# A change to a kernel

A Trainium2 kernel in raw Bass. Each change is traced through the code before it is run; then its result is given, and at the end why.

## The inputs

From the reference program:

~~~python
D_MODEL = 1024
BATCH = 1
SEQ = 512
DEPTH = 2
DEC_BATCH = 8
DEC_SEQ = 8
PAST_LEN = 4096
PAGE_SIZE = 128
N_EVEN = (DEPTH + 1) // 2
N_ODD = DEPTH // 2
HALF = D_MODEL // 2
MLSTM_HEADS = 4
MLSTM_HD = HALF // MLSTM_HEADS
RWKV_HD = 64
RWKV_HEADS = HALF // RWKV_HD
RWKV_W_LORA = 64
RWKV_A_LORA = 64
RWKV_G_LORA = 128
GLA_HEADS = 4
GLA_DK = HALF // 2 // GLA_HEADS
GLA_DV = HALF // GLA_HEADS
GLA_QK = GLA_HEADS * GLA_DK
GLA_GATE_RANK = 16
GLA_TAU = 16.0
S5_CH = HALF
S5_GROUP = 16
S5_GROUPS = S5_CH // S5_GROUP
S5_P = 64
D_FF = ((8 * D_MODEL // 3 + 255) // 256) * 256
CONV_W = 3
CHUNK = 64
EPS = 1e-6
RWKV_LN_EPS = 64e-5
M_INIT = -1e30
MLSTM_COLS = 4 * HALF + 2 * MLSTM_HEADS
RWKV_COLS = 3 * HALF + RWKV_W_LORA + RWKV_A_LORA + RWKV_G_LORA
EVEN_COLS = MLSTM_COLS + RWKV_COLS
GLA_COLS = 2 * GLA_QK + 2 * HALF + GLA_GATE_RANK
ODD_COLS = GLA_COLS + S5_CH
kernel_name = 'hybrid_mlstm_rwkv7_gla_s5_step'
~~~

The reference program's inputs, by name, type and shape:

~~~text
x_prompt: float32 [1, 512, 1024]
x_sample: float32 [8, 8, 1024]
state_mlstm_C: float32 [1, 8, 4, 128, 128]
state_mlstm_n: float32 [1, 8, 4, 128]
state_mlstm_m: float32 [1, 8, 4]
state_rwkv_S: float32 [1, 8, 8, 64, 64]
state_rwkv_shift: float32 [1, 8, 1792]
state_gla_S: float32 [1, 8, 4, 64, 128]
state_s5_re: float32 [1, 8, 32, 64]
state_s5_im: float32 [1, 8, 32, 64]
state_ffn_conv: float32 [2, 8, 2, 5632]
norm_mix: float32 [2, 1024]
norm_ffn: float32 [2, 1024]
norm_final: float32 [1024]
e_w_in: float32 [1, 1024, 3848]
e_b_if: float32 [1, 8]
e_mu: float32 [1, 1792]
e_w0: float32 [1, 512]
e_w_up: float32 [1, 64, 512]
e_a0: float32 [1, 512]
e_a_up: float32 [1, 64, 512]
e_g_up: float32 [1, 128, 512]
e_k_k: float32 [1, 512]
e_k_a: float32 [1, 512]
e_r_k: float32 [1, 512]
e_ln_m_g: float32 [1, 512]
e_ln_r_g: float32 [1, 512]
e_ln_r_b: float32 [1, 512]
e_w_out: float32 [1, 1024, 1024]
o_w_in: float32 [1, 1024, 2064]
o_a_up: float32 [1, 16, 256]
o_a_b: float32 [1, 256]
o_ln_g: float32 [1, 512]
o_lam_re: float32 [1, 32, 64]
o_lam_im: float32 [1, 32, 64]
o_log_step: float32 [1, 32]
o_b_re: float32 [1, 32, 64, 16]
o_b_im: float32 [1, 32, 64, 16]
o_c_re: float32 [1, 32, 16, 64]
o_c_im: float32 [1, 32, 16, 64]
o_d: float32 [1, 512]
o_w_glu: float32 [1, 512, 512]
o_w_out: float32 [1, 1024, 1024]
f_w_up: float32 [2, 1024, 5632]
f_conv_w: float32 [2, 3, 5632]
f_conv_b: float32 [2, 5632]
f_w_down: float32 [2, 2816, 1024]
~~~

## The kernel

This version passes the check below. Parts that the changes do not touch are left out, as marked.

~~~python
from contextlib import ExitStack
import numpy as np
import concourse.bass as bass
from concourse import mybir
from concourse.alu_op_type import AluOpType as ALU
F32 = mybir.dt.float32
ACT = mybir.ActivationFunctionType
AX = mybir.AxisListType
P = 128
D_MODEL, SEQ, DEC_BATCH, DEC_SEQ = 1024, 512, 8, 8
HALF = D_MODEL // 2
NSAMP = DEC_BATCH * DEC_SEQ
T = SEQ + NSAMP
TH = T // 2
KT = D_MODEL // P
D_FF = ((8 * D_MODEL // 3 + 255) // 256) * 256
FT = D_FF // P
NSEQ = 1 + DEC_BATCH
MH, MHD = 4, 128
RP, RHD = 4, 64
GH, GDK, GDV = 4, 64, 128
L = 128
LR = 64
NCH = SEQ // L
NCR = SEQ // LR
# ... lines 26 to 44 left out
CHUNK0 = {}
# ... lines 46 to 48 left out
    CHUNK0[_name] = _u
# ... lines 50 to 53 left out
AHEAD = FT - KT
USE = {}
# ... lines 56 to 58 left out
    USE[_name] = _u
# ... lines 60 to 91 left out
    s, tt = i[:, None], i[None]
# ... lines 93 to 114 left out
class Chain:
    def __init__(self, eng, sem):
        self.eng, self.sem, self.n, self.i, self.per = eng, sem, 0, None, 0
    def __call__(self, ins):
        ins.then_inc(self.sem, 1)
# ... lines 120 to 124 left out
    def loop(self, i, per, first=0):
        self.i, self.per, self.start = i, per, self.n
        self.n -= per * first
        self.first = first
    def end_loop(self, times):
        assert self.n + self.per * self.first - self.start == self.per, (self.n - self.start, self.per)
        self.n = self.start + self.per * times
        self.i = None
def program(nc, d, o):
    ctx = ExitStack()
    with ctx:
        def sb(name, *shape):
            return ctx.enter_context(nc.sbuf_tensor(name, list(shape), F32))
        def both(name, *shape):
            with nc.sbuf_tensor(name + "_r", list(shape), mybir.dt.float32r) as rounded:
                pass
            return sb(name, *shape), rounded
# ... lines 142 to 150 left out
        S = Sems()
        xT = sb("xT", P, KT, T)
        hT, hT_r = both("hT", P, KT, T)
        w_ring = sb("w_ring", P, 2, KT * P)
        dual, dual_r = both("dual", P, 5632)
# ... lines 156 to 162 stand in the diff
        R_EARLY, R_LATE = (0, FT * T), (15896, FT * T)
        with nc.sbuf_tensor("arena_r0", [P, R_EARLY[1]], mybir.dt.float32r) as arena_r0:
            with nc.sbuf_tensor("gap", [P, R_LATE[0] - R_EARLY[1]], F32):
                with nc.sbuf_tensor("arena_r1", [P, R_LATE[1]], mybir.dt.float32r) as arena_r1:
                    pass
        arena = sb("arena", P, NA)
# ... lines 169 to 173 left out
        def at(off, *shape, mem=None):
            n = int(np.prod(shape))
            assert off + n <= NA, (off, n)
            v = (arena if mem is None else mem)[:, off:off + n]
            if len(shape) == 1:
                return v
            names = [f"a{i}" for i in range(len(shape))]
            return v.rearrange(f"p ({' '.join(names)}) -> p {' '.join(names)}", **dict(zip(names[1:], shape[1:])))
# ... lines 182 to 195 left out
        def tt(eng, out, a, b, op):
            return eng.tensor_tensor(out, a, b, op)
        def stt(out, a, s, b, op0, op1):
            return nc.vector.scalar_tensor_tensor(out=out, in0=a, scalar=s, in1=b, op0=op0, op1=op1)
# ... lines 200 to 219 left out
        r_f, r_i, r_B, r_m, r_a, r_s, r_w, r_e = (rows[0:4, k, :] for k in range(8))
# ... lines 221 to 241 left out
        DUAL, ARENA = 0, 1
        def on(where, off, *shape):
            if where == DUAL:
                return at(off, *shape, mem=dual_r)
            r, base = (arena_r0, R_EARLY[0]) if off < R_LATE[0] else (arena_r1, R_LATE[0])
            assert off - base + int(np.prod(shape)) <= R_LATE[1]
            return at(off - base, *shape, mem=r)
        w_hi, w_lo = (on(DUAL, o, 2, KT * P) for o in (0, 2 * KT * P))
# ... lines 250 to 254 left out
        for name_, off in (("e_out", 4608), ("ffn0", 15896), ("o_in", 22848), ("o_out", 4608), ("ffn1", 15896)):
            H_HI[name_] = [on(ARENA, off + T * k, T) for k in range(KT)]
# ... lines 257 to 266 left out
        PF = at(X0 + 1536, 2, 4, 64)
# ... lines 268 to 270 left out
        Sr = at(W4 + 932, 4, 64)
        QT = at(W4 + 676, 4, 64)
        Gs = at(9216, 2, 4, 320)
# ... lines 274 to 280 stand in the diff
        act_hi = on(ARENA, 15896, FT, T)
        block = ctx.enter_context(nc.Block())
        WL = [S("w_landed0"), S("w_landed1")]
        FREE = [S("psum_free0"), S("psum_free1")]
        def all_free(eng, name, n):
            for s in range(2):
                eng.wait_ge(FREE[s], (USE[name] + n) // 2 + 1)
# ... lines 288 to 290 left out
        wad = at(10048, KT, GRANK)
# ... lines 292 to 332 left out
        UC, US = (at(17408 + 2048 * k, SG, NBP) for k in range(2))
# ... lines 334 to 341 left out
        def odd_sp(sp, stream, out):
            sp.wait_ge(S("proj_done"), USE["down0"] + 8)
# ... lines 344 to 353 left out
            sp.wait_ge(S("proj_done"), USE["o_in"] + O_TILES)
# ... lines 355 to 385 left out
            stream("o_out")
            sp.wait_ge(S("proj_done"), USE["ffn1"])
            sp.wait_ge(S("out_written"), 16 * 7)
# ... lines 389 to 396 stand in the diff
        FSPLIT = 11
        def input_matrices(E, chain, cs, tmp, done, k0, k1):
            n, tmp = cs.stop - cs.start, tmp[:, :, cs]
            for k in range(k0, k1):
                s = BL - 1 - k
                new, nsw = FZ[:, :, s, cs], fsw[:, k % 2, :, cs]
                if k == 0:
                    x, sw, r, i = BC4[:, 0, :, cs], BC4[:, 1, :, cs], wr, wis
                else:
                    x, sw, r, i = FZ[:, :, s + 1, cs], fsw[:, (k + 1) % 2, :, cs], lr, lis
# ... lines 407 to 436 left out
        def odd_pool(pool, chain):
            pool.wait_ge(S("s5_lam"), 1)
            pool.wait_ge(S("s5_bx_in"), 48)
            pool.wait_ge(S("proj_done"), USE["o_in"] + O_TILES)
# ... lines 441 to 446 left out
        def odd_pe(pe, norm, project, head_norm):
# ... lines 448 to 465 left out
            for c in range(NCH + 1):
                n, c0 = (L, L * c) if c < NCH else (NSAMP, SEQ)
# ... lines 468 to 571 left out
        def odd_act(act, A, chain, norm, evac, head_norm, split_h):
# ... lines 573 to 575 left out
            A(halves(adown), PP[2][0:GRANK, :, 0:TH], ACT.Copy).then_inc(S("ad_copied"), 1)
# ... lines 577 to 580 left out
            for t in range(2):
                chain(A(BC[:, t, :], BC[:, t, :], ACT.Exp, scale=-1.0))
                A(BC[:, t, :], BC[:, t, :], ACT.Ln, bias=1.0).then_inc(S("gl_sp"), 1)
# ... lines 584 to 610 left out
            for c in range(NCH + 1):
                n, c0 = (L, L * c) if c < NCH else (NSAMP, SEQ)
                act.wait_ge(S("gl_tok"), c + 1)
                A(vt[0:n].rearrange("p a b -> p (a b)"), bank(4)[0:n, :], ACT.Copy)
                A(kgt[0:n].rearrange("p a b -> p (a b)"), bank(5)[0:n, 0:256], ACT.Copy).then_inc(S("gl_tokc"), 1)
# ... lines 616 to 625 left out
            for b in range(8):
                act.wait_ge(S("s5_ft"), b + 1)
                A(FZT[:, 4 * b:4 * b + 4, :].rearrange("p a b -> p (a b)"), bank(b % 2), ACT.Copy).then_inc(
                    S("s5_ftc"), 1)
            for b in range(8):
                act.wait_ge(S("s5_k"), b + 1)
                A(Kb[:, 4 * b:4 * b + 4, :].rearrange("p a b -> p (a b)"), bank(2 + b % 2)[0:SC, :],
                  ACT.Copy).then_inc(S("s5_kc"), 1)
            act.wait_ge(S("M_in"), 16 * BL)
            for b in range(8):
                act.wait_ge(S("s5_z"), b + 1)
                A(ZZ[:, 0, 4 * b:4 * b + 4, :].rearrange("p a b -> p (a b)"), bank(4 + b % 2)[:, 0:4 * NB],
                  ACT.Copy).then_inc(S("s5_zc"), 1)
            for e, (b, (g0, g1)) in enumerate(zip(Y_BANKS, Y_GROUPS)):
                act.wait_ge(S("s5_y"), e + 1)
                A(Yb[:, g0:g1, :].rearrange("p a b -> p (a b)"), bank(b)[:, 0:(g1 - g0) * NB],
                  ACT.Copy).then_inc(S("s5_yc"), 1)
# ... lines 643 to 649 left out
        def odd_dve(dve, V, chain, norm_split, residual, head_norm, split_h):
# ... lines 651 to 675 left out
            def diffs(k):
# ... lines 677 to 681 left out
                tt(V, high, bh, ref, ALU.subtract).then_inc(S("gl_d"), 1)
# ... lines 683 to 693 left out
            for out, shift in ((t_s, 0.0), (t_c, np.pi / 2)):
# ... lines 695 to 700 left out
                ins = V.tensor_scalar(out, out, -3.1415925, None, ALU.max)
                if shift:
                    ins.then_inc(S("s5_ab"), 1)
# ... lines 704 to 763 left out
            dve.wait_ge(S("proj_done"), USE["o_in"] + O_TILES)
# ... lines 765 to 812 left out
            cs = slice(0, FSPLIT)
# ... lines 814 to 821 left out
            while n < NBP:
                c0, s0, c1, s1 = UC[:, :, 0:n], US[:, :, 0:n], UC[:, :, n:2 * n], US[:, :, n:2 * n]
# ... lines 824 to 871 left out
        def _(sp):
            def stream(name):
                c0 = CHUNK0[name]
                if name in RUNS:
                    t0, n = RUNS[name]
                    with sp.Fori(0, (n - 2) // 2) as i:
                        for s in range(2):
                            sp.wait_ge(S("w_split"), 2 * i + (c0 + s + 1))
                            sp.dma_start(w_ring[:, s, :], d["w"][bass.ds(2 * i + (t0 + 2 + s), 1)].rearrange(
                                "a p n -> p (a n)")).then_inc(WL[s], 16)
                    done = c0 + n
                else:
                    l = int(name[4:])
                    def load(e, i):
                        tile, j = e // 3, e % 3
                        k0, nk = DCH[j]
                        if i is None:
                            sp.wait_ge(S("w_split"), c0 + e - 1)
                            src = d["w_down"][8 * l + tile, :, k0 * P:(k0 + nk) * P]
                        else:
                            sp.wait_ge(S("w_split"), 6 * i + (c0 + e - 1))
                            src = d["w_down"][bass.ds(2 * i + (8 * l + tile), 1), :, k0 * P:(k0 + nk) * P].rearrange(
                                "a p n -> p (a n)")
                        sp.dma_start(w_ring[:, e % 2, 0:nk * P], src).then_inc(WL[e % 2], 16)
# ... lines 896 to 904 left out
                for s in range(2):
                    sp.wait_ge(S("w_split"), done + s - 1)
                    if nxt in RUNS:
                        sp.dma_start(w_ring[:, s, :], d["w"][RUNS[nxt][0] + s]).then_inc(WL[s], 16)
                    else:
                        k0, nk = DCH[s]
                        sp.dma_start(w_ring[:, s, 0:nk * P], d["w_down"][8 * int(nxt[4:]), :, k0 * P:(k0 + nk) * P]
                                     ).then_inc(WL[s], 16)
            nout = [0]
            def out(name, src):
                nout[0] += 16
                sp.dma_start(o[name], src).then_inc(S("out_written"), 16)
# ... lines 917 to 922 left out
            for s in range(2):
                sp.dma_start(w_ring[:, s, :], d["w"][s]).then_inc(WL[s], 16)
# ... lines 925 to 928 left out
            sp.dma_start(convp[:], d["convp"]).then_inc(S("e_small_in"), 16)
            stream("e_in")
            sp.wait_ge(S("proj_done"), E_TILES)
            sp.dma_start(Csf, d["C"]).then_inc(S("C_in"), 16)
            for s in range(2):
                sp.wait_ge(S(f"ext_free{s}"), 1 + 7)
# ... lines 935 to 944 left out
            sp.wait_ge(S("rk_st"), NCR + 1)
# ... lines 946 to 948 left out
            stream("e_out")
            sp.wait_ge(S("sS_written"), 16)
            sp.wait_ge(S("proj_done"), USE["ffn0"])
# ... lines 952 to 959 stand in the diff
                sp.wait_ge(S(n), 16)
            sp.wait_ge(S("out_written"), nout[0])
        @block.gpsimd
        def _(pool):
            G = nc.gpsimd
            chain = Chain(pool, S("pool_chain"))
            def split(w, hi, lo, sem):
                one = (bc(ones[:, 0:w.shape[1]], 2, w.shape[2]) if len(w.shape) == 3
                       else ones[:, 0:1].to_broadcast(list(w.shape)))
                chain(tt(G, hi, w, one, ALU.mult))
                tt(G, lo, w, hi, ALU.subtract).then_inc(sem, 1)
            def chunk(s, n=KT * P):
                split(w_ring[:, s, 0:n], w_hi[:, s, 0:n], w_lo[:, s, 0:n], S("w_split"))
            def project(name, first=0):
                with pool.Fori(first, RUNS[name][1] // 2) as i:
                    chain.loop(i, 2, first)
                    for s in range(2):
                        pool.wait_ge(WL[s], 16 * i + 16 * (CHUNK0[name] // 2 + 1))
# ... lines 978 to 985 stand in the diff
                        tile, j = e // 3, e % 3
                        pool.wait_ge(WL[e % 2], 48 * i + 16 * (CHUNK0[f"down{l}"] // 2 + e // 2 + 1))
                        if j == 1:
                            pool.wait_ge(S("proj_done"), 2 * i + (USE[f"down{l}"] + tile))
                        else:
                            pool.wait_ge(S("chunk_used"), 4 * i + (16 * l + 2 * tile + (j == 2) + 1))
                        chunk(e % 2, DCH[j][1] * P)
                    chain.end_loop(4)
# ... lines 994 to 997 left out
            for s in range(2):
                pool.wait_ge(WL[s], 16)
                chunk(s)
            project("e_in", 1)
            for p in range(RP):
                a, cum, em = (prep[:, k, p % 2, :] for k in (1, 2, 4))
                pool.wait_ge(S("rw_exp"), p + 1)
                pool.wait_ge(S("rw_k"), p + 1)
                tt(G, BK[:, p, 0, :], BK[:, p, 0, :], em, ALU.mult)
                tt(G, BK[:, p, 1, :], a, em, ALU.mult)
# ... lines 1008 to 1014 stand in the diff
            split(wad, wad_hi, wad_lo, S("small_split"))
            project("o_in")
# ... lines 1017 to 1023 stand in the diff
            def norm(n):
                for k in range(KT):
                    pe.wait_ge(S("sq_ready"), 8 * n + k + 1)
                    for a in range(2):
                        last = mm(PP[3][:, a, 0:TH], ones, sq[:, k % 2, a * TH:(a + 1) * TH], k == 0, k == KT - 1)
                    last.then_inc(S("sq_used"), 1)
            def project(name):
                n = RUNS[name][1]
                for s in range(2):
                    pe.wait_ge(S("w_split"), CHUNK0[name] + s + 1)
                    pe.wait_ge(FREE[s], USE[name] // 2 + 1)
                    for k in range(KT):
                        if s == 0:
                            pe.wait_ge(S("h_lo"), 8 * SPLIT[name] + k + 1)
                        c = slice(k * P, (k + 1) * P)
                        for a in range(2):
                            h = slice(a * TH, (a + 1) * TH)
                            last = mm3(PP[s][:, a, 0:TH], w_hi[:, s, c], w_lo[:, s, c],
                                       H_HI[name][k][:, h], hT_r[:, k, h], k == 0, k == KT - 1)
                    last.then_inc(S("proj_done"), 1)
                with pe.Fori(1, n // 2) as i:
                    for s in range(2):
                        pe.wait_ge(S("w_split"), 2 * i + (CHUNK0[name] + s + 1))
                        pe.wait_ge(FREE[s], i + (USE[name] // 2 + 1))
                        for a in range(2):
                            h = slice(a * TH, (a + 1) * TH)
                            for k in range(KT):
                                c = slice(k * P, (k + 1) * P)
                                last = mm3(PP[s][:, a, 0:TH], w_hi[:, s, c], w_lo[:, s, c],
                                           H_HI[name][k][:, h], hT_r[:, k, h], k == 0, k == KT - 1)
                        last.then_inc(S("proj_done"), 1)
            def down(l):
                c0 = CHUNK0[f"down{l}"]
                with pe.Fori(0, 4) as i:
                    for s in range(2):
                        pe.wait_ge(FREE[s], i + (USE[f"down{l}"] // 2 + 1))
                        for j, (k0, nk) in enumerate(DCH):
                            c = (3 * s + j) % 2
                            pe.wait_ge(S("w_split"), 6 * i + (c0 + 3 * s + j + 1))
                            pe.wait_ge(S("act_lo"), FT * l + (AHEAD if k0 + nk <= AHEAD else FT if k0 + nk == FT
                                                              else k0 + nk))
                            for a in range(2):
                                h = slice(a * TH, (a + 1) * TH)
                                for k in range(k0, k0 + nk):
                                    b = slice((k - k0) * P, (k - k0 + 1) * P)
                                    last = mm3(PP[s][:, a, 0:TH], w_hi[:, c, b], w_lo[:, c, b],
                                               act_hi[:, (k + KT) % FT, h], act_lo[:, k, h], k == 0,
                                               k == FT - 1)
                            last.then_inc(S("proj_done" if j == 2 else "chunk_used"), 1)
            def head_norm(nm, src, sqs, avg, mean=True):
                if mean:
                    for h in range(4):
                        pe.wait_ge(S("hn_src"), HN[nm] + h + 1)
                        for a in range(2):
                            last = mm(PP[h][:, a, 0:TH], avg, src[:, h, a * TH:(a + 1) * TH])
                        last.then_inc(S("hn_mean"), 1)
                for h in range(4):
                    pe.wait_ge(S("hn_sq"), HN[nm] + h + 1)
                    for a in range(2):
                        last = mm(PP[h][:, a, 0:TH], avg, sqs[:, h, a * TH:(a + 1) * TH])
# ... lines 1084 to 1090 stand in the diff
                    if h >= 2:
                        pe.wait_ge(S("ml_qh"), h - 1)
                    for a in range(2):
                        last = mm(PP[h % 2][:, a, 0:TH], sel[:, h, :], r_s[:, a * TH:(a + 1) * TH])
                    last.then_inc(S("ml_bcast"), 1)
                for h in range(MH):
                    mm(bank(4)[:, 12 * h:12 * h + 12], sel[:, h, :], r_dec[:, 0:12])
# ... lines 1098 to 1104 stand in the diff
                    cols = slice(c0, c0 + n)
                    if c:
                        pe.wait_ge(S("ml_att"), c)
                    for h in range(MH):
                        mm(bank(0)[0:n, h * n:(h + 1) * n], zm[:, 4 + h, cols], zm[:, h, cols])
                    for h in range(MH):
# ... lines 1111 to 1115 left out
                    for h in range(MH):
                        nc.tensor.transpose(bank(2)[0:n, h * P:(h + 1) * P], zm[:, 8 + h, cols], ident)
                    for h in range(MH):
# ... lines 1119 to 1125 left out
                    for h in range(MH):
# ... lines 1127 to 1138 left out
                        last = mm(den, col4(h, P), qn[:, h, 0:n], False, h == MH - 1)
                    last.then_inc(S("ml_nd"), 1)
                    if c < NCH:
                        for h in range(MH):
# ... lines 1143 to 1153 left out
                            last.then_inc(S("ml_supd"), 1)
                pe.wait_ge(S("ml_den"), 1)
                pe.wait_ge(S("ml_sst"), 11)
# ... lines 1157 to 1163 stand in the diff
                    pe.wait_ge(S("rw_kksq"), p + 1)
                    for a in range(2):
                        last = mm(PP[0][64:72, a, 0:TH], col8(p), AR[:, p, 1, a * TH:(a + 1) * TH], p == 0,
# ... lines 1167 to 1242 left out
                def seq_r1(c):
                    g = c % 2
                    pe.wait_ge(S("rk_tokc"), 2 * c + 2)
                    pe.wait_ge(S("rk_st"), c + 1 if c < NCR else NCR + 1)
                    if c == NCR:
                        pe.wait_ge(S("rS_in"), 16)
                        pe.wait_ge(S("rk_uc"), c)
                        for p in range(RP):
                            for r in rows2():
                                for j in range(8):
# ... lines 1253 to 1259 stand in the diff
                    for p in range(RP):
                        for r in rows2():
                            out = bank(5)[r, 64 * p:64 * p + 64]
                            if c < NCR:
# ... lines 1264 to 1267 left out
                    last.then_inc(S("rk_r1"), 1)
                def seq_u(c):
                    pe.wait_ge(S("rk_r1c"), c + 1 if c < NCR else NCR + 2)
                    for q in range(2):
                        pe.wait_ge(S(f"rk_lc{q}"), 6 * c + (6 if c < NCR else 3))
# ... lines 1273 to 1328 left out
                pe.wait_ge(S("rk_yc"), NCR + 1)
# ... lines 1330 to 1361 left out
        def _(act):
            A = nc.scalar.activation
            chain = Chain(act, S("act_chain"))
            def norm(n):
                for k in range(KT):
                    if n == 0:
                        act.wait_ge(S(f"x_in{k // 4}"), 16 * (1 + k // 4))
                    else:
                        act.wait_ge(FREE[k % 2], USE[ADDS[n - 1]] // 2 + k // 2 + 2)
# ... lines 1371 to 1375 left out
                A(rstd[:, :], rstd[:, :], ACT.Exp, scale=-0.5).then_inc(S("rstd_ready"), 1)
            def split_h(name):
                q = SPLIT[name]
                for k in range(KT):
                    if name[1:] == "_out":
                        act.wait_ge(S("ycat"), (0 if name == "e_out" else 8) + k + 1)
                    else:
                        act.wait_ge(S("h_ready"), 8 * {"e_in": 0, "ffn0": 1, "o_in": 2, "ffn1": 3}[name] + k + 1)
                    A(H_HI[name][k], hT[:, k, :], ACT.Copy).then_inc(S("h_hi"), 1)
            def evac(name, j0, n, func, dst, scale=1.0):
                with act.Fori(0, n // 2) as i:
                    for s in range(2):
                        act.wait_ge(S("proj_done"), 2 * i + (USE[name] + j0 + s + 1))
                        out = dst[:, bass.ds(2 * i + s, 1), :].rearrange("p a n -> p (a n)")
                        A(halves(out), pair(s), func, scale=scale).then_inc(FREE[s], 1)
            def to_ext(s, lead):
                e = ext[:, s, :]
                A(e[:, lead:lead + TH], PP[s][:, 0, 0:TH], ACT.Copy)
                A(e[:, lead + TH:lead + SEQ], PP[s][:, 1, 0:SEQ - TH], ACT.Copy)
                samp = e[:, lead + SEQ:lead + SEQ + (8 + lead) * 8].rearrange("p (j n) -> p j n", j=8)
                return A(samp[:, :, lead:lead + 8],
                         PP[s][:, 1, SEQ - TH:TH].rearrange("p (j n) -> p j n", j=8), ACT.Copy)
            def head_norm(nm, src, sqs, n, eps, mean=True):
                for h in range(4):
                    act.wait_ge(S("hn_xc" if mean else "hn_src"), HN[nm] + h + 1)
                    A(sqs[:, h, :], src[:, h, :], ACT.Square).then_inc(S("hn_sq"), 1)
                for h in range(4):
                    act.wait_ge(S("hn_var"), HN[nm] + h + 1)
                    ins = A(halves(sqs[:, h, :]), pair(h), ACT.Ln, scale=1.0 / n, bias=eps)
                chain(ins)
# ... lines 1406 to 1429 stand in the diff
            act.wait_ge(S("gates_done"), 1)
            A(halves(r_i), PP[2][0:4, :, 0:TH], ACT.Identity, bias=v_("b_if", rows=4))
# ... lines 1432 to 1438 stand in the diff
            evac("e_in", 12, 4, ACT.Sigmoid, zm[:, 12:16, :])
            with act.Fori(0, 7) as i:
                for s in range(2):
                    act.wait_ge(S("proj_done"), 2 * i + (16 + s + 1))
                    act.wait_ge(S(f"ext_free{s}"), i + 1)
                    to_ext(s, 1).then_inc(FREE[s], 1)
            act.wait_ge(S("ml_rows"), 1)
            for r in (r_s, r_w, r_dec[:, 0:12]):
                A(r, r, ACT.Exp).then_inc(S("ml_exps"), 1)
            A(r_e, r_m, ACT.Exp, scale=-1.0).then_inc(S("ml_exps"), 1)
            for c in range(NCH + 1):
                n, c0 = (L, L * c) if c < NCH else (NSAMP, SEQ)
# ... lines 1451 to 1454 left out
                A(zm[:, 4:8, c0:c0 + n], bank(4)[:, 0:4 * n].rearrange("p (h n) -> p h n", h=4), ACT.Copy)
                A(r_s[:, c0:c0 + n], bank(5)[0:4, 0:n], ACT.Abs).then_inc(S("ml_outc"), 1)
# ... lines 1457 to 1466 left out
            for q, p in enumerate((1, 2, 3, 0)):
                act.wait_ge(S("rw_gate"), q + 1)
                A(halves(hT[:, 4 + p, :]), pair(p), ACT.Copy).then_inc(S("rw_gatec"), 1)
            for p in range(RP):
# ... lines 1471 to 1476 left out
                for q, b in ((0, "w0"), (1, "a0")):
                    A(halves(prep[:, q, p % 2, :]), pair(2 * (p % 2) + q), ACT.Sigmoid,
                      bias=v_(b, p)).then_inc(S("rw_sig"), 1)
                act.wait_ge(S("rw_cum"), p + 1)
                A(prep[:, 4, p % 2, :], prep[:, 2, p % 2, :], ACT.Exp, scale=-1.0)
                A(prep[:, 2, p % 2, :], prep[:, 2, p % 2, :], ACT.Exp)
# ... lines 1483 to 1491 stand in the diff
                A(U, bank(5)[:, 256:512].rearrange("p (a b) -> p a b", a=4), ACT.Copy).then_inc(S("rk_uc"), 1)
            def y_copy(c):
                act.wait_ge(S("rk_y"), c + 1)
                A(yr[:, :, LR * c:LR * c + LR], bank(6)[:, 0:256].rearrange("p (a b) -> p a b", a=4),
                  ACT.Copy).then_inc(S("rk_yc"), 1)
            act.wait_ge(S("rw_prep"), 4)
            act.wait_ge(S("rw_pool"), 4)
            for c in range(NCR + 1):
                if c >= 2:
                    act.wait_ge(S("rk_s"), c - 1)
                for q in range(2):
                    act.wait_ge(S("rk_tok"), 2 * c + q + 1)
                    A(tok[:, c % 2, 2 * q:2 * q + 2, :, :].rearrange("p a b c -> p (a b c)"), bank(4)[:, 0:384],
                      ACT.Copy).then_inc(S("rk_tokc"), 1)
# ... lines 1506 to 1524 left out
        def _(dve):
# ... lines 1526 to 1534 left out
            def low(name, k):
                dve.wait_ge(S("h_hi"), 8 * SPLIT[name] + k + 1)
                tt(V, hT_r[:, k, :], hT[:, k, :], H_HI[name][k], ALU.subtract).then_inc(S("h_lo"), 1)
# ... lines 1538 to 1544 left out
            def split_h(name):
                for k in range(KT):
                    low(name, k)
            def residual(name):
                with dve.Fori(0, 4) as i:
                    for s in range(2):
                        dve.wait_ge(S("proj_done"), 2 * i + (USE[name] + s + 1))
                        x = xT[:, bass.ds(2 * i + s, 1), :].rearrange("p a n -> p (a n)")
                        tt(V, halves(x), pair(s), halves(x), ALU.add).then_inc(FREE[s], 1)
            def head_norm(nm, src, sqs, n, mean=True):
                if mean:
                    for h in range(4):
                        dve.wait_ge(S("hn_mean"), HN[nm] + h + 1)
                        stt(halves(src[:, h, :]), pair(h), -1.0 / n, halves(src[:, h, :]), ALU.mult,
                            ALU.add).then_inc(S("hn_xc"), 1)
# ... lines 1560 to 1615 stand in the diff
                sf, si = r_a[:, 0:64], r_s[:, 0:64]
                chain(V.tensor_copy(sf, r_f[:, SEQ:T]))
                chain(V.tensor_copy(si, r_i[:, SEQ:T]))
# ... lines 1619 to 1624 left out
                chain(tt(V, r_i, r_i, r_B, ALU.subtract))
                chain(tt(V, r_a, r_B, r_m, ALU.subtract))
# ... lines 1627 to 1642 left out
            def token_shift():
                dve.wait_ge(S("e_small_in"), 80)
                chain(V.memset(ext[:, :, 0:1], 0.0))
                for s in range(2):
                    dve.sem_inc(S(f"ext_free{s}"), 1)
                tmp = sq
                with dve.Fori(0, 7) as i:
                    chain.loop(i, 4)
                    for s in range(2):
                        dve.wait_ge(FREE[s], i + (8 + 2))
                        e = ext[:, s, :]
                        samp = e[:, 1 + SEQ:1 + SEQ + 72].rearrange("p (j n) -> p j n", j=8)
                        k = 2 * i + s
                        sin = shin[:, bass.ds(k, 1), :].rearrange("p a n -> p (a n)")
                        so = shout[:, bass.ds(k, 1), :].rearrange("p a n -> p (a n)")
                        mu = vec[:, bass.ds(k + VEC["mu"], 1)]
                        z = zr[:, bass.ds(k, 1), :].rearrange("p a n -> p (a n)")
                        chain(V.tensor_copy(samp[:, :, 0], sin))
                        d1 = tmp[:, s, :]
                        tt(V, d1[:, 0:SEQ], e[:, 0:SEQ], e[:, 1:SEQ + 1], ALU.subtract)
                        chain(tt(V, d1[:, SEQ:T].rearrange("p (j n) -> p j n", j=8), samp[:, :, 0:8],
                                 samp[:, :, 1:9], ALU.subtract))
                        stt(z[:, 0:SEQ], d1[:, 0:SEQ], mu, e[:, 1:SEQ + 1], ALU.mult, ALU.add)
                        stt(z[:, SEQ:T].rearrange("p (j n) -> p j n", j=8),
                            d1[:, SEQ:T].rearrange("p (j n) -> p j n", j=8), mu, samp[:, :, 1:9], ALU.mult,
                            ALU.add).then_inc(S("shifted"), 1)
                        V.tensor_copy(so[:, 0:1], e[:, SEQ:SEQ + 1])
                        V.tensor_copy(so[:, 1:9], samp[:, :, 8]).then_inc(S(f"ext_free{s}"), 1)
                    chain.end_loop(7)
            def mlstm():
                for h in range(MH):
# ... lines 1674 to 1680 stand in the diff
                V.memset(vaug[:, :, 128:129], 1.0)
                chain(V.memset(Cst, 0.0))
                for c in range(NCH + 1):
                    n, c0 = (L, L * c) if c < NCH else (NSAMP, SEQ)
# ... lines 1685 to 1692 left out
                    q = qh[:, :, c0:c0 + n]
# ... lines 1694 to 1706 left out
                    if c < NCH:
                        tt(V, ktok, kp, bc(wlc[:, c, :], 2, 128), ALU.mult).then_inc(S("ml_tokc"), 1)
                        dve.wait_ge(S("ml_upd"), c + 1)
                        for h in range(MH):
                            last = stt(Cst[:, h, :], Cst[:, h, :], decb[:, h, c:c + 1],
# ... lines 1712 to 1714 left out
                    else:
                        vt.then_inc(S("ml_tokc"), 1)
                        chain(tt(V, wlm[0:64], bc(wlc[0:64, c, :], 2, 8), bc(seqmask[0:64, :], 1, 4), ALU.mult))
                        for h in range(MH):
# ... lines 1719 to 1724 left out
                        for g in range(11):
                            e0, e1 = 3 * g, min(3 * g + 3, 32)
                            dve.wait_ge(S("ml_supd"), g + 1)
# ... lines 1728 to 1734 stand in the diff
                head_norm("mn", zm[:, 4:8, :], zm[:, 8:12, :], MHD)
                dve.wait_ge(S("sC_written"), 16)
                for h in range(MH):
                    stt(hT[:, h, :], zm[:, 4 + h, :], v_("ln_m_g", h), zm[:, 12 + h, :], ALU.mult,
                        ALU.mult).then_inc(S("ycat"), 1)
            def rwkv_prep():
# ... lines 1741 to 1755 left out
                for p in range(RP):
# ... lines 1757 to 1760 left out
                    tt(V, ex, cum, ld, ALU.subtract).then_inc(S("rw_cum"), 1)
# ... lines 1762 to 1770 left out
                    stt(kk, kk, -1.0, ex, ALU.mult, ALU.mult).then_inc(S("rw_prep"), 1)
            def rwkv():
# ... lines 1773 to 1781 left out
                def level(c, k):
                    top = 5 if c < NCR else 2
                    for q in range(2):
# ... lines 1785 to 1790 left out
                        else:
                            dst = new[:, :, 1, :] if k < top else PF[:, c % 2, 2 * q:2 * q + 2, :]
# ... lines 1793 to 1811 left out
                dve.wait_ge(S("rk_uc"), NCR + 1)
# ... lines 1813 to 1827 left out
                dve.wait_ge(S("rk_yc"), NCR + 1)
# ... lines 1829 to 1833 left out
            for s in range(2):
                dve.sem_inc(FREE[s], 1)
# ... lines 1836 to 1861 left out
def host_arrays(x_prompt, x_sample, state_mlstm_C, state_mlstm_n, state_mlstm_m, state_rwkv_S, state_rwkv_shift,
# ... lines 1863 to 1896 left out
    cs = np.stack([_pairs(state_ffn_conv[k].reshape(16, -1)) for k in range(2)])
# ... lines 1898 to 1920 left out
def _tokens(y):
    y = y.transpose(1, 0, 2).reshape(D_MODEL, T).T
    return y[:SEQ].reshape(1, SEQ, D_MODEL), y[SEQ:].reshape(DEC_BATCH, DEC_SEQ, D_MODEL)
# ... lines 1924 to 1934 left out
def _conv(c):
    return c.reshape(P, FT, 2, NSEQ, 2).transpose(3, 4, 2, 1, 0).reshape(NSEQ, 2, 2 * D_FF)
def kernel(**inputs):
# ... lines 1938 to 1944 stand in the diff
    r = run(nc, [{f"in_{k}": v for k, v in ins.items()}], core_ids=[0]).results[0]
    r = {k: r[f"out_{k}"] for k in OUT}
    p, s = _even_states(r)
# ... lines 1948 to 1954 left out
~~~

## The check

Each version is built for the chip and then run in the instruction-level simulator with its race detector on. The run must end, and the outputs must be finite and agree with the reference within bounds. A version can fail by a data race, a semaphore race, a deadlock, NaN or inf, wrong values, a read of memory that it has not written, or a refusal by the build. The simulator fills memory that was never written with NaN and refuses most reads of bytes that still belong to an earlier tile.

## Change 1, to the kernel above

~~~diff
--- before.py
+++ after.py
@@ -156,7 +156,9 @@
         cst = sb("cst", P, NCONST)
         vec = sb("vec", P, NVEC)
         convp = sb("convp", P, 2, CONVC)
-        ext = sb("ext", P, 2, 2 + SEQ + 10 * DEC_BATCH)
+        ext = sb("ext", P, 2, 2 + SEQ + 10 * DEC_BATCH + 8)
+        NCV = 2 + SEQ + 10 * DEC_BATCH
+        cv = sb("cv", P, 2, 2, NCV)
         rstd = sb("rstd", P, T)
         sq = sb("sq", P, 2, T)
         NA = 28632
@@ -274,7 +276,6 @@
         SS = at(9216 + 2560, 4, 8, 64)
         UVm = dring[:, 0:4096].rearrange("p (a q j n) -> p a q j n", a=2, q=4, j=8)
         actv = at(0, FT, T)
-        cv = at(12672, 3, T)
         convin = at(14400, 2 * FT, 16)
         convout = at(15104, 2 * FT, 18)
         act_lo = on(ARENA, 0, FT, T)
@@ -389,8 +390,7 @@
             sp.dma_start(convin, d["conv_state"][1]).then_inc(S("convin_in"), 16)
             stream("ffn1")
             stream("down1")
-            for s in range(2):
-                sp.wait_ge(S(f"ext_free{s}"), 1 + 7 + 2 * FT)
+            sp.wait_ge(S("conv_out"), 4 * FT)
             out("conv1", convout)
             sp.wait_ge(S("h_ready"), 40)
             out("y", hT[:])
@@ -952,8 +952,7 @@
             sp.dma_start(convin, d["conv_state"][0]).then_inc(S("convin_in"), 16)
             stream("ffn0")
             stream("down0")
-            for s in range(2):
-                sp.wait_ge(S(f"ext_free{s}"), 1 + 7 + FT)
+            sp.wait_ge(S("conv_out"), 2 * FT)
             out("conv0", convout)
             odd_sp(sp, stream, out)
             for n in ("sC_written", "sS_written", "sG_written"):
@@ -978,8 +977,37 @@
                         pool.wait_ge(S("proj_done"), 2 * i + (USE[name] + s - 1))
                         chunk(s)
                     chain.end_loop(RUNS[name][1] // 2 - first)
+            def ffn(l):
+                name = f"ffn{l}"
+                for s in range(2):
+                    pool.wait_ge(WL[s], 16 * (CHUNK0[name] // 2 + 1))
+                    pool.wait_ge(S("proj_done"), USE[name] + s - 1)
+                    chunk(s)
+                for s in range(2):
+                    pool.wait_ge(S(f"ext_free{s}"), 1 + 7 + FT * l)
+                G.memset(ext[:, :, 0:2], 0.0)
+                pool.wait_ge(S("convin_in"), 16 * (l + 1))
+                def state_in(t):
+                    i, s = t // 2, t % 2
+                    pool.wait_ge(S(f"ext_free{s}"), 1 + 7 + FT * l + i)
+                    samp = ext[:, s, 2 + SEQ:NCV].rearrange("p (j n) -> p j n", j=8)
+                    G.tensor_copy(samp[:, :, 0:2], convin[:, t, :].rearrange("p (j n) -> p j n", j=8)).then_inc(
+                        S("conv_in"), 1)
+                def state_out(t):
+                    i, s = t // 2, t % 2
+                    pool.wait_ge(FREE[s], i + (USE[name] // 2 + 2))
+                    last2 = ext[:, s, SEQ:NCV + 8].rearrange("p (j n) -> p j n", j=9)[:, :, 0:2]
+                    G.tensor_copy(convout[:, t, :].rearrange("p (j n) -> p j n", j=9), last2).then_inc(
+                        S("conv_out"), 1)
+                state_in(0)
+                state_in(1)
+                for t in range(2 * FT):
+                    state_out(t)
+                    if t + 2 < 2 * FT:
+                        state_in(t + 2)
             def down(l):
                 pool.wait_ge(S("proj_done"), USE[f"down{l}"] - 1)
+                pool.wait_ge(S("w_split"), CHUNK0[f"down{l}"])
                 with pool.Fori(0, 4) as i:
                     chain.loop(i, 6)
                     for e in range(6):
@@ -1008,7 +1036,7 @@
                 tt(G, AR[:, p, 1, :], zr[:, p, :], cum, ALU.mult).then_inc(S("rw_pool"), 1)
             pool.wait_ge(S("rs_st"), 1)
             project("e_out")
-            project("ffn0")
+            ffn(0)
             down(0)
             pool.wait_ge(S("chunk_used"), 17)
             pool.wait_ge(S("o_small_in"), 32)
@@ -1017,7 +1045,7 @@
             odd_pool(pool, chain)
             pool.wait_ge(S("s5_y"), len(Y_BANKS))
             project("o_out")
-            project("ffn1")
+            ffn(1)
             down(1)
         @block.tensor
         def _(pe):
@@ -1084,7 +1112,7 @@
                     last.then_inc(S("hn_var"), 1)
             def mlstm():
                 pe.wait_ge(S("consts_in"), 16)
-                pe.wait_ge(S("ml_exps"), 4)
+                pe.wait_ge(S("ml_exps"), 5)
                 pe.wait_ge(FREE[0], USE["e_out"] // 2 + 1)
                 pe.wait_ge(FREE[1], USE["e_out"] // 2 + 1)
                 for h in range(MH):
@@ -1098,7 +1126,7 @@
                 for c in range(NCH + 1):
                     n = L if c < NCH else NSAMP
                     last = mm(bank(4)[0:n, 48 + 4 * c:52 + 4 * c], r_w[:, L * c:L * c + n], ident[0:4, 0:4])
-                last.then_inc(S("ml_small"), 1)
+                last.then_inc(S("ml_bcast"), 1)
                 pe.wait_ge(S("ml_qh"), 4)
                 for c in range(NCH + 1):
                     n, c0 = (L, L * c) if c < NCH else (NSAMP, SEQ)
@@ -1157,7 +1185,7 @@
                 for h in range(MH):
                     for a in range(2):
                         last = mm(PP[h][:, a, 0:TH], sel[:, h, :], r_s[:, a * TH:(a + 1) * TH])
-                    last.then_inc(S("ml_emt"), 1)
+                    last.then_inc(S("ml_bcast"), 1)
                 head_norm("mn", zm[:, 4:8, :], zm[:, 8:12, :], ones)
             def rwkv():
                 for p in range(RP):
@@ -1253,7 +1281,7 @@
                                     e = SEQ + 8 * j
                                     last = mm(bank(5)[r, 64 * p + 8 * j:64 * p + 8 * j + 8], SS[r, p, j, :],
                                               AR[r, p, 0, e:e + 8])
-                        last.then_inc(S("rs_qt"), 1)
+                        last.then_inc(S("rk_r1"), 1)
                         pe.wait_ge(S("rk_r1c"), NCR + 1)
                     elif c:
                         pe.wait_ge(S("rk_uc"), c)
@@ -1406,24 +1434,44 @@
                 for h in range(4):
                     A(sqs[:, h, :], sqs[:, h, :], ACT.Exp, scale=-0.5).then_inc(S("hn_std"), 1)
             def ffn(l):
-                base = USE[f"ffn{l}"]
-                for first, end in ((0, AHEAD), (AHEAD, FT)):
-                    with act.Fori(first, end) as i:
-                        for s in range(2):
-                            act.wait_ge(S("proj_done"), 2 * i + (base + s + 1))
-                            act.wait_ge(S(f"ext_free{s}"), i + (1 + 7 + FT * l))
-                            to_ext(s, 2).then_inc(FREE[s], 1)
-                        act.wait_ge(S("gate_conv"), i + (1 + FT * l))
-                        A(cv[:, 2, :], cv[:, 1, :], ACT.Silu).then_inc(S("silu_done"), 1)
-                        if end == AHEAD:
-                            act.wait_ge(S("act_ready"), i + (1 + FT * l))
-                            src, dst = (v[:, bass.ds(i + o, 1), :].rearrange("p a n -> p (a n)")
-                                        for v, o in ((actv, 0), (act_hi, KT)))
-                            A(dst, src, ACT.Copy).then_inc(S("act_hi"), 1)
+                name = f"ffn{l}"
+                base, c0 = USE[name], CHUNK0[name]
+                def weight_hi(t):
+                    act.wait_ge(WL[t % 2], 16 * ((c0 + t) // 2 + 1))
+                    act.wait_ge(S("proj_done"), base + t - 1)
+                    A(w_hi[:, t % 2, :], w_ring[:, t % 2, :], ACT.Copy).then_inc(S("w_hi"), 1)
+                def silu(i):
+                    act.wait_ge(S("ext_free1"), 1 + 7 + FT * l + i + 1)
+                    g = cv[:, i % 2, 1, 0:NCV - 2]
+                    A(g, g, ACT.Silu).then_inc(S("silu_done"), 1)
+                def hi(i):
+                    act.wait_ge(S("act_ready"), i + (1 + FT * l))
+                    A(act_hi[:, (i + KT) % FT, :], actv[:, i, :], ACT.Copy).then_inc(S("act_hi"), 1)
+                for i in range(FT):
+                    for s in range(2):
+                        t = 2 * i + s
+                        if t + 2 < 2 * FT:
+                            weight_hi(t + 2)
+                        act.wait_ge(S("proj_done"), base + t + 1)
+                        act.wait_ge(S(f"ext_free{s}"), 1 + 7 + FT * l + i)
+                        if 2 * FT * l + t >= 2:
+                            act.wait_ge(S("conv_out"), 2 * FT * l + t - 1)
+                        to_ext(s, 2).then_inc(FREE[s], 1)
+                        act.wait_ge(FREE[s], base // 2 + i + 2)
+                        act.wait_ge(S("conv_in"), 2 * FT * l + t + 1)
+                        if FT * l + i >= 2:
+                            act.wait_ge(S("act_ready"), FT * l + i - 1)
+                        p0 = 8 * i + 4 * s
+                        A(cv[:, i % 2, s, 0:NCV - 2], ext[:, s, 0:NCV - 2], ACT.Identity, bias=convp[:, l, p0 + 3:p0 + 4],
+                          scale=convp[:, l, p0:p0 + 1]).then_inc(S("tap0"), 1)
+                        if s == 0 and i:
+                            silu(i - 1)
+                        if s == 1 and 0 < i <= AHEAD:
+                            hi(i - 1)
+                silu(FT - 1)
                 act.wait_ge(S("proj_done"), base + 2 * FT)
                 for k in range(AHEAD, FT):
-                    act.wait_ge(S("act_ready"), k + 1 + FT * l)
-                    A(act_hi[:, k - AHEAD, :], actv[:, k, :], ACT.Copy).then_inc(S("act_hi"), 1)
+                    hi(k)
             norm(0)
             split_h("e_in")
             act.wait_ge(S("x_in1"), 32)
@@ -1432,7 +1480,7 @@
             chain(A(halves(r_f), PP[2][32:36, :, 0:TH], ACT.Identity, bias=v_("b_if", rows=4, r0=32)))
             chain(A(r_B, r_f, ACT.Abs))
             chain(A(r_B, r_B, ACT.Exp, scale=-1.0))
-            A(r_B, r_B, ACT.Ln, bias=1.0).then_inc(S("ml_softplus"), 1)
+            A(r_B, r_B, ACT.Ln, bias=1.0).then_inc(S("ml_exps"), 1)
             evac("e_in", 0, 4, ACT.Copy, zm[:, 0:4, :])
             evac("e_in", 4, 4, ACT.Copy, zm[:, 4:8, :], MHD ** -0.5)
             evac("e_in", 8, 4, ACT.Copy, zm[:, 8:12, :])
@@ -1483,9 +1531,9 @@
                 A(prep[:, 3, p % 2, :], prep[:, 3, p % 2, :], ACT.Exp).then_inc(S("rw_exp"), 1)
             def r1_copy(c):
                 if c == NCR:
-                    act.wait_ge(S("rs_qt"), 1)
+                    act.wait_ge(S("rk_r1"), NCR + 1)
                     A(QT, bank(5)[:, 0:256].rearrange("p (a b) -> p a b", a=4), ACT.Copy).then_inc(S("rk_r1c"), 1)
-                act.wait_ge(S("rk_r1"), c + 1)
+                act.wait_ge(S("rk_r1"), c + 1 if c < NCR else NCR + 2)
                 A(R1, bank(5)[:, 0:256].rearrange("p (a b) -> p a b", a=4), ACT.Copy).then_inc(S("rk_r1c"), 1)
             def u_copy(c):
                 act.wait_ge(S("rk_u"), c + 1)
@@ -1560,56 +1608,47 @@
                 for h in range(4):
                     dve.wait_ge(S("hn_std"), HN[nm] + h + 1)
                     chain(tt(V, src[:, h, :], src[:, h, :], sqs[:, h, :], ALU.mult))
-            def conv_pair(l, i):
-                base = USE[f"ffn{l}"] // 2
-                for s in range(2):
-                    dve.wait_ge(FREE[s], i + (base + 2))
-                    e = ext[:, s, :]
-                    samp = e[:, 2 + SEQ:2 + SEQ + 80].rearrange("p (j n) -> p j n", j=8)
-                    par = convp[:, l, :].rearrange("p (t s k) -> p t s k", s=2, k=4)[
-                        :, bass.ds(i, 1), s, :].rearrange("p a k -> p (a k)")
-                    cin = convin.rearrange("p (t s) k -> p t s k", s=2)[:, bass.ds(i, 1), s, :].rearrange(
-                        "p a k -> p (a k)").rearrange("p (j n) -> p j n", j=8)
-                    cout = convout.rearrange("p (t s) k -> p t s k", s=2)[:, bass.ds(i, 1), s, :].rearrange(
-                        "p a k -> p (a k)")
-                    chain(V.tensor_copy(samp[:, :, 0:2], cin))
-                    c = cv[:, s, :]
-                    cs = c[:, SEQ:T].rearrange("p (j n) -> p j n", j=8)
-                    V.tensor_scalar(c[:, 0:SEQ], e[:, 0:SEQ], par[:, 0:1], par[:, 3:4], ALU.mult, ALU.add)
-                    chain(V.tensor_scalar(cs, samp[:, :, 0:8], par[:, 0:1], par[:, 3:4], ALU.mult, ALU.add))
-                    for k in (1, 2):
-                        stt(c[:, 0:SEQ], e[:, k:k + SEQ], par[:, k:k + 1], c[:, 0:SEQ], ALU.mult, ALU.add)
-                        ins = stt(cs, samp[:, :, k:k + 8], par[:, k:k + 1], cs, ALU.mult, ALU.add)
-                        if k == 1 or s == 0:
-                            chain(ins)
-                        else:
-                            ins.then_inc(S("gate_conv"), 1)
-                    V.tensor_copy(cout[:, 0:2], e[:, SEQ:SEQ + 2])
-                    V.tensor_copy(cout[:, 2:18].rearrange("p (j n) -> p j n", j=8),
-                                  samp[:, :, 8:10]).then_inc(S(f"ext_free{s}"), 1)
-                dve.wait_ge(S("silu_done"), i + (1 + FT * l))
-                out = actv[:, bass.ds(i, 1), :].rearrange("p a n -> p (a n)")
-                tt(V, out, cv[:, 0, :], cv[:, 2, :], ALU.mult).then_inc(S("act_ready"), 1)
             def ffn(l):
-                chain(V.memset(ext[:, :, 0:2], 0.0))
-                dve.wait_ge(S("convin_in"), 16 * (l + 1))
-                for first, end in ((0, AHEAD), (AHEAD, FT)):
-                    with dve.Fori(first, end) as i:
-                        chain.loop(i, 7, first)
-                        conv_pair(l, i)
-                        if end == AHEAD:
-                            dve.wait_ge(S("act_hi"), i + (1 + FT * l))
-                            lo, x, hi = (v[:, bass.ds(i + o, 1), :].rearrange("p a n -> p (a n)")
-                                         for v, o in ((act_lo, 0), (actv, 0), (act_hi, KT)))
-                            tt(V, lo, x, hi, ALU.subtract).then_inc(S("act_lo"), 1)
-                        chain.end_loop(end - first)
+                name = f"ffn{l}"
+                def weight_lo(t):
+                    dve.wait_ge(S("w_hi"), (2 * FT - 2) * l + t - 1)
+                    b = t % 2
+                    tt(V, w_lo[:, b, :], w_ring[:, b, :], w_hi[:, b, :], ALU.subtract).then_inc(S("w_split"), 1)
+                def gated(i):
+                    dve.wait_ge(S("silu_done"), i + (1 + FT * l))
+                    dve.wait_ge(S("ext_free0"), 1 + 7 + FT * l + i + 1)
+                    x, g = cv[:, i % 2, 0, :], cv[:, i % 2, 1, :]
+                    tt(V, actv[:, i, 0:SEQ], x[:, 0:SEQ], g[:, 0:SEQ], ALU.mult)
+                    xs, gs = (v[:, 2 + SEQ:NCV].rearrange("p (j n) -> p j n", j=8)[:, :, 0:8] for v in (x, g))
+                    tt(V, actv[:, i, SEQ:T].rearrange("p (j n) -> p j n", j=8), xs, gs, ALU.mult).then_inc(
+                        S("act_ready"), 1)
+                def lo(i):
+                    dve.wait_ge(S("act_hi"), i + (1 + FT * l))
+                    tt(V, act_lo[:, i, :], actv[:, i, :], act_hi[:, (i + KT) % FT, :],
+                       ALU.subtract).then_inc(S("act_lo"), 1)
+                n = NCV - 2
+                dve.wait_ge(S("w_split"), CHUNK0[name] + 2)
+                for i in range(FT):
+                    for s in range(2):
+                        t = 2 * i + s
+                        if t + 2 < 2 * FT:
+                            weight_lo(t + 2)
+                        e, c, p0 = ext[:, s, :], cv[:, i % 2, s, 0:n], 8 * i + 4 * s
+                        dve.wait_ge(S("tap0"), 2 * FT * l + t + 1)
+                        stt(c, e[:, 1:1 + n], convp[:, l, p0 + 1:p0 + 2], c, ALU.mult, ALU.add).then_inc(S("tap1"), 1)
+                        if s == 0 and i:
+                            gated(i - 1)
+                        if s == 1 and 0 < i <= AHEAD:
+                            lo(i - 1)
+                        dve.wait_ge(S("tap1"), 2 * FT * l + t + 1)
+                        stt(c, e[:, 2:2 + n], convp[:, l, p0 + 2:p0 + 3], c, ALU.mult, ALU.add).then_inc(
+                            S(f"ext_free{s}"), 1)
+                gated(FT - 1)
                 for k in range(AHEAD, FT):
-                    dve.wait_ge(S("act_hi"), k + 1 + FT * l)
-                    tt(V, act_lo[:, k, :], actv[:, k, :], act_hi[:, k - AHEAD, :],
-                       ALU.subtract).then_inc(S("act_lo"), 1)
+                    lo(k)
             def mlstm_rows():
                 dve.wait_ge(S("consts_in"), 16)
-                dve.wait_ge(S("ml_softplus"), 1)
+                dve.wait_ge(S("ml_exps"), 1)
                 chain(stt(r_f, r_f, 0.0, r_B, ALU.min, ALU.subtract))
                 chain(V.tensor_tensor_scan(r_B, c_("scan128", T, 4), r_f, 0.0, ALU.mult, ALU.add))
                 dve.wait_ge(S("e_small_in"), 80)
@@ -1674,7 +1713,7 @@
                     dve.wait_ge(S("ml_bcast"), h + 1)
                     tt(V, halves(qh[:, h, :]), halves(zm[:, h, :]), pair(h % 2), ALU.mult).then_inc(S("ml_qh"), 1)
                 dve.wait_ge(S("ml_qh"), 4)
-                dve.wait_ge(S("ml_small"), 1)
+                dve.wait_ge(S("ml_bcast"), MH + 1)
                 V.tensor_copy(decb.rearrange("p a b -> p (a b)"), bank(4)[:, 0:48])
                 V.tensor_copy(wlc[:, 0:NCH, :].rearrange("p a b -> p (a b)"), bank(4)[:, 48:48 + 4 * NCH])
                 V.tensor_copy(wlc[0:64, NCH, :], bank(4)[0:64, 48 + 4 * NCH:52 + 4 * NCH])
@@ -1728,7 +1767,7 @@
                             tt(V, Csf[:, e0:e1, :], Csf[:, e0:e1, :], bank(6 + g % 2)[:, 0:129 * (e1 - e0)].rearrange(
                                 "p (a b) -> p a b", b=129), ALU.add).then_inc(S("ml_sst"), 1)
                 for h in range(MH):
-                    dve.wait_ge(S("ml_emt"), h + 1)
+                    dve.wait_ge(S("ml_bcast"), MH + h + 2)
                     tt(V, halves(zm[:, 4 + h, :]), halves(zm[:, 4 + h, :]), pair(h),
                        ALU.mult).then_inc(S("hn_src"), 1)
                 dve.wait_ge(S("hn_src"), 4)
@@ -1938,7 +1977,7 @@
     import concourse.bacc as bacc
     from concourse.bass_utils import run_bass_kernel_spmd as run
     ins = host_arrays(**{k: np.asarray(v) for k, v in inputs.items()})
-    nc = bacc.Bacc("TRN2", target_bir_lowering=False, num_devices=1)
+    nc = bacc.Bacc("TRN2", target_bir_lowering=False, num_devices=1, dynamic_dma_scratch_size=1024)
     d = {k: nc.dram_tensor(f"in_{k}", v.shape, F32, kind="ExternalInput").ap() for k, v in ins.items()}
     o = {k: nc.dram_tensor(f"out_{k}", v, F32, kind="ExternalOutput").ap() for k, v in OUT.items()}
     program(nc, d, o)
~~~

### Trace

1. Hunks in order.
- Allocations: `ext` grows to 602 columns per slot, `NCV` = 2+512+80 = 594, and `cv` becomes its own tensor [P,2,2,594]. The arena `cv` goes.
- SP: `conv0` and `conv1` wait on `conv_out` 2·FT and 4·FT instead of `ext_free`.
- Pool: new `ffn(l)` with two chunks, a memset, state copies in and out (`conv_in`, `conv_out`). `down` gains a `w_split` wait.
- PE: `ml_exps` 5, `ml_small` and `ml_emt` folded into `ml_bcast`, `rs_qt` folded into `rk_r1`.
- ACT: unrolled `ffn` with weight hi parts (`w_hi`), first tap (`tap0`), silu and `act_hi`.
- DVE: unrolled `ffn` with `w_lo`, `tap1`, last tap, gating and `act_lo`.
- Host: `dynamic_dma_scratch_size=1024`.

2. Space. `cv` adds 2·2·594·4 = 9504 bytes and `ext` adds 2·8·4 = 64, together 9568 per partition. The Trainium skill's SBUF page puts the descriptor scratch at 16 KiB. Cutting it to 1024 returns 15360, so the demand falls by 5792. The scratch serves DMAs issued from Pool; every printed `dma_start` is on `sp`. Left-out Pool lines are not judged.

3. Geometry. D_FF = 2816, so FT = 22 and AHEAD = 14. `to_ext(s, 2)` fills columns 2..513 and, in each ten-column group from 514, the last eight. `state_in` fills the first two of each group and the memset fills 0..1. Columns 0..593 are all written. The taps read 0:592, 1:593 and 2:594, and `cv` gets 0..591. Does `gated` read past that? The last group starts at 584 and its columns 0:8 end at 591. It closes.

4. `state_out` views 512..601 as 9 groups of 10 and takes two each: 512,513, then 522,523, up to 592,593. These are the last prompt pair and the last pair of each sample. Columns 594..601 are in the view's span but no element names them.

5. Parameters. The old layout `(t s k)` with k=4 makes pair i, half s start at 8i+4s, which is `p0`. Tap 0 is `p0`, the bias `p0+3`, then `p0+1` and `p0+2`. All are [P,1] fp32 operands, and the Trainium skill's ScalarE page allows per-partition pointers for scale and bias. Pool touches only SBUF.

6. Weights. `weight_hi(t)` waits `WL[t % 2]` at `16 * ((c0 + t) // 2 + 1)` and `proj_done` at base+t-1. For t=2 that is base+1, tile 0 done, so slot 0 is free. t=43 needs base+42, tile 41 done. `weight_lo(t)` waits `w_hi` at 42l+t-1: 1 for t=2, 42 for t=43, then 43 for l=1, t=2. Its `w_split` increment follows both reads of `w_ring`, so SP's reload is ordered after ACT's read too.

7. Can Pool and DVE increments of `w_split` mix? Pool makes c0+1 and c0+2; DVE first waits `CHUNK0[name] + 2`, then adds 42, reaching c0+44. Pool's `down` waits `CHUNK0[f"down{l}"]`, the same value, before its next increment. The turns are strict.

8. Pool start. `chunk(1)` waits `proj_done` ≥ USE, so the previous projection has finished before the memset of `ext`. The wait `ext_free` 8+22l matches 1 initial, 7 from `token_shift` and 22 per earlier ffn. The memset has no increment of its own. Each Q7 core does its share in order, and `conv_in` fires only when all cores finish the later copy, so `tap0`'s wait `conv_in` ≥ 44l+t+1 covers it. No Pool instruction here reads another Pool instruction's output.

9. `ext` reuse. `to_ext(t)` waits `ext_free` at 8+22l+i (last tap of t-2) and `conv_out` at 44l+t-1 (`state_out(t-2)`). For t=2: 9 and 1. For t=43: 29 and 42. `state_in(t)` waits the same `ext_free`. Its columns 514,515,… differ from `state_out`'s 522,523,…. ACT's own read after write has `FREE[s]` ≥ base//2+i+2, which is the count left by that `to_ext`.

10. `cv` reuse. `tap0` of pair i writes `cv[i % 2]` after `act_ready` ≥ 22l+i-1, which is `gated(i-2)`: i=2 needs 1. `tap1` waits `tap0`; the last tap waits `tap1` explicitly. `silu(i)` waits `ext_free1` at 8+22l+i+1. `gated` waits `silu_done` and `ext_free0`. The same-engine read after write on DVE is therefore covered by a semaphore.

11. Deadlock, middle trip i=5. ACT at t=10: `weight_hi(12)` needs tile 10, whose weights were split by DVE at t=8. `to_ext(10)` needs `state_out(8)`. Tap 0 needs `state_in(10)`, which waits the last tap of t=8, and `gated(3)`. Then `silu(4)` needs the last tap of t=9. DVE at t=10: `weight_lo(12)`, tap 1, `gated(4)` after `silu(4)`, last tap. ACT at t=11: `to_ext(11)` needs `state_out(9)`; Pool reaches it after `state_in(10)`. Tap 0 needs `state_in(11)`, behind the last tap of t=9. `hi(4)` needs `gated(4)`, already issued. DVE's `lo(4)` waits `hi(4)`, which does not need the last tap of t=11. No cycle appears.
First trip: `state_in(0)` and `state_in(1)` need no new work, so tap 0 can start. Last trip: no loads past tile 43, and `silu(21)`, `gated(21)` follow the loop.

12. `act_hi` slots. `(i+8)%22` gives 8..21 for i<14 and 0..7 for 14..21, as PE's `(k + KT) % FT` reads. Slots 0..7 hold the ffn `H_HI`, and those writes wait `proj_done` base+44. `0 < i <= AHEAD` covers `hi(0..13)` and `lo(0..13)`. `act_lo` overlays `actv` slot by slot, and `lo` waits `act_hi`, after ACT's read.

13. SP. `conv_out` reaches 44 and 88. The wait for 44 also follows Pool's last `state_in` read of `convin`, so the second load is safe. For l=1, `state_out` overwrites `convout` only after `convin_in` 32, which is behind SP's `out_written` 16·7; whether those seven include conv0 depends on left-out lines.

14. Merged counts. `ml_exps`: softplus 1, then four, total 5; DVE waits 1, PE 5. `ml_bcast`: 1..4, then 5, then 6..9; DVE waits h+1, 5, and MH+h+2 = 6..9. `rk_r1`: NCR from the prompt chunks, then NCR+1, NCR+2; both ACT waits match. Five semaphores leave (`gate_conv`, `ml_softplus`, `ml_small`, `ml_emt`, `rs_qt`) and five come (`w_hi`, `conv_in`, `conv_out`, `tap0`, `tap1`), so the total does not rise. Left-out waits on these names cannot be checked.

15. Weighing. No fault follows from the printed lines. The riskiest new access is ACT's `to_ext` over an `ext` slot that Pool and DVE both read; `act.wait_ge(S("conv_out"), 2 * FT * l + t - 1)` with the `ext_free` wait closes it. The remaining risk is in the small scratch and in left-out waiters. The forecast is a pass.

Verdict before the run: it passes the check (chance of passing: 82 in 100).

### Result

The version passed the check. It also gave the right result on a Trainium2 chip.

## Why change 1 passed

A near version read memory that it had not written, or went out of bounds:

~~~text
RuntimeError: Attempt to read data for sbuf tensor cv (id: 16) accessed memory that's partially uninitialized
~~~

From that version to this one:

~~~diff
--- before.py
+++ after.py
@@ -1443,5 +1443,5 @@
                 def silu(i):
                     act.wait_ge(S("ext_free1"), 1 + 7 + FT * l + i + 1)
-                    g = cv[:, i % 2, 1, :]
+                    g = cv[:, i % 2, 1, 0:NCV - 2]
                     A(g, g, ACT.Silu).then_inc(S("silu_done"), 1)
                 def hi(i):
~~~

The new `cv` is allocated with `NCV` = 2+512+80 = 594 columns, but each tap covers only `NCV - 2` = 592. The third tap reads `e[:, 2:2 + n]`, columns 2 to 593 of `ext`, and 593 is the last column of `ext` that is written. Columns 592 and 593 of `cv` are never written.

Every consumer must therefore stop at 591. `tap0` writes `0:NCV - 2`, and the two `stt` taps use `0:n`. `gated` reads eight of each ten columns from 514; its last group begins at 584 and ends at 591. The in-place `silu` must stop there too, and `g = cv[:, i % 2, 1, 0:NCV - 2]` keeps it inside.

The near version had `g = cv[:, i % 2, 1, :]`, which also takes 592 and 593. Its message names `cv` as "partially uninitialized", which fits a 594-column read with 592 written. The slice is the only differing line. The deciding rule comes from the check and the message: memory never written may not be read by an activation like this `silu`, even where no output uses it.

The trace in hindsight. The forecast was right. Step 3 decided it only partly: it set the written range of `cv` at 0 to 591 and tested `gated`, but never the slice of `silu`. Step 10 treats `silu(i)` for order alone, and step 15 names `to_ext` as riskiest.

Step 8 is false in "No Pool instruction here reads another Pool instruction's output": in `chunk(s)` the subtract of `split` reads the `hi` that the preceding multiply wrote. That multiply is wrapped in `chain(...)`, whose waiting lines are left out.

The pass settles, for the check, the left-out waiters of step 14 and the reuse of `convout` in step 13. It and the chip run settle that the smaller scratch of step 2 was workable here.

To carry over. When a fused sweep over a padded row replaces separate segments, compare the columns that every producer writes with the slice of every consumer, in-place activations included. A `:` that an instruction reads whole, over a buffer allocated wider than its written range, is a read of unwritten memory.
